# A change to a kernel

A Trainium2 kernel in raw Bass. Each change is traced through the code before it is run; then its result is given, and at the end why.

## The inputs

From the reference program:

~~~python
D_MODEL = 1024
BATCH = 1
SEQ = 512
DEPTH = 2
RG_WIDTH = 1024
RG_BLOCKS = 16
RG_BLOCK_DIM = RG_WIDTH // RG_BLOCKS
CONV_WIDTH = 4
RG_C = 8.0
SB_HEADS = 8
SB_HEAD_DIM = 64
SB_WIDTH = SB_HEADS * SB_HEAD_DIM
FOX_HEADS = 8
FOX_HEAD_DIM = 64
FOX_WIDTH = FOX_HEADS * FOX_HEAD_DIM
N_BRANCHES = 3
D_FF = 2816
Q_BLOCK = 128
N_SUBLAYERS = 3
EPS = 1e-6
IN_SIZES = (RG_WIDTH, RG_WIDTH, 3 * SB_WIDTH, 3 * FOX_WIDTH, FOX_HEADS, N_BRANCHES * D_MODEL)
N_IN = sum(IN_SIZES)
kernel_name = "hybrid_rglru_stickbreak_fox_macaron_adaln"
_drawn_inputs = setup_inputs
def setup_inputs(seed: int = 0) -> dict:
    key = jax.random.key(seed)
    ks = jax.random.split(key, 32)
    f32 = jnp.float32
    L, D = DEPTH, D_MODEL
    def nrm(k, shape, fan_in, mult=1.0):
        return jax.random.normal(k, shape, f32) * (mult * fan_in ** -0.5)
    def gain(k, shape):
        return 1.0 + 0.01 * jax.random.normal(k, shape, f32)
    def small(k, shape):
        return 0.01 * jax.random.normal(k, shape, f32)
    a_c = jax.random.uniform(ks[12], (L, RG_WIDTH), f32, 0.9, 0.999)
    a = a_c ** (1.0 / RG_C)
    rg_lam = jnp.log(a) - jnp.log1p(-a)
    return {
        "x": jax.random.normal(ks[0], (BATCH, SEQ, D), f32),
        "c": jax.random.normal(ks[1], (BATCH, D), f32),
        "ffn1_norm": gain(ks[2], (L, D)),
        "ffn1_w1": nrm(ks[3], (L, D, D_FF), D),
        "ffn1_w3": nrm(ks[4], (L, D, D_FF), D),
        "ffn1_w2": nrm(ks[5], (L, D_FF, D), D_FF),
        "mix_norm": gain(ks[6], (L, D)),
        "w_in": nrm(ks[7], (L, D, N_IN), D),
        "conv_w": nrm(ks[8], (L, CONV_WIDTH, RG_WIDTH), CONV_WIDTH),
        "conv_b": small(ks[9], (L, RG_WIDTH)),
        "rg_wa": nrm(ks[10], (L, RG_BLOCKS, RG_BLOCK_DIM, RG_BLOCK_DIM), RG_BLOCK_DIM),
        "rg_ba": small(ks[11], (L, RG_WIDTH)),
        "rg_wx": nrm(ks[13], (L, RG_BLOCKS, RG_BLOCK_DIM, RG_BLOCK_DIM), RG_BLOCK_DIM),
        "rg_bx": small(ks[14], (L, RG_WIDTH)),
        "rg_lam": rg_lam,
        "fox_bf": jax.random.uniform(ks[15], (L, FOX_HEADS), f32, 2.0, 5.0),
        "merge_b": small(ks[16], (L, N_BRANCHES * D)),
        "w_rg": nrm(ks[17], (L, RG_WIDTH, D), RG_WIDTH),
        "w_sb": nrm(ks[18], (L, SB_WIDTH, D), SB_WIDTH),
        "w_fox": nrm(ks[19], (L, FOX_WIDTH, D), FOX_WIDTH),
        "w_o": nrm(ks[20], (L, D, D), D),
        "ffn2_norm": gain(ks[21], (L, D)),
        "ffn2_w1": nrm(ks[22], (L, D, D_FF), D),
        "ffn2_w3": nrm(ks[23], (L, D, D_FF), D),
        "ffn2_w2": nrm(ks[24], (L, D_FF, D), D_FF),
        "ada_w": nrm(ks[25], (L, D, N_SUBLAYERS * 3 * D), D, 0.1),
        "ada_b": small(ks[26], (L, N_SUBLAYERS * 3 * D)),
        "final_norm": gain(ks[27], (D,)),
        "final_ada_w": nrm(ks[28], (D, 2 * D), D, 0.1),
        "final_ada_b": small(ks[29], (2 * D,)),
    }
def setup_inputs(seed=0):
    import zlib
    import numpy as np
    out = dict(_drawn_inputs(seed))
    spreads = {}
    factors = {'ffn1_norm': 8.0,
     'mix_norm': 7.141,
     'rg_ba': 40.046,
     'rg_bx': 32.16,
     'merge_b': 25.251,
     'ffn2_norm': 27.759,
     'final_norm': 39.027,
     'final_ada_b': 4.052,
     'conv_b': 5.665}
    for name, (base, spread) in spreads.items():
        noise = np.random.default_rng([zlib.crc32(name.encode()), seed]).standard_normal(out[name].shape)
        drawn = base * np.exp(spread * noise) if base else spread * noise
        out[name] = __import__('jax').numpy.asarray(drawn.astype(out[name].dtype))
    for name, factor in factors.items():
        out[name] = (out[name] * factor).astype(out[name].dtype)
    return out
~~~

## The kernel

This version passes the check below. Parts that the changes do not touch are left out, as marked.

~~~python
from contextlib import ExitStack
import concourse.bass as bass
from concourse import mybir
F32 = mybir.dt.float32
F32R = mybir.dt.float32r
ALU = mybir.AluOpType
ACT = mybir.ActivationFunctionType
AX = mybir.AxisListType
P = 128
D = 1024
T = 512
DEPTH = 2
DFF = 2816
KD = D // P
KF = DFF // P
UB = 8
HEADS = 8
PAIRS = HEADS
# ... lines 19 to 22 left out
FFN_UNITS = 2 * KF + KF * KD // UB
U_FFN = (0, FFN_UNITS + 88)
U_RG = FFN_UNITS
# ... lines 26 to 28 left out
UNITS = 2 * FFN_UNITS + 88
# ... lines 30 to 35 left out
V_CONVB, V_BA, V_BX, V_LAM = 128, 136, 144, 152
V_MERGEB = 160
V_FOXB = 184
NV = 185
# ... lines 40 to 48 left out
    def __init__(self, sem, per_layer, before=0):
        self.sem, self.per_layer, self.before = sem, per_layer, before
    def at(self, l, k):
        assert k + self.before > 0
        return l * self.per_layer + k + self.before
def trunk(nc, w_units, ada_w, vecs, wf, wab, c_rows, x_in, out):
    with ExitStack() as ctx:
        def sb(name, shape, dt=F32):
            return ctx.enter_context(nc.sbuf_tensor(name, shape, dt))
        def sig(name, per_layer=0, before=0):
            return Signal(ctx.enter_context(nc.semaphore(name)), per_layer, before)
        x = sb("x", [P, KD, T])
        h_hi = sb("h_hi", [P, KD, T], F32R)
        h_lo = sb("h_lo", [P, KD, T], F32R)
# ... lines 63 to 66 left out
        vec = sb("vec", [P, NV])
# ... lines 68 to 71 left out
        neg_sp = sb("neg_sp", [P, KD])
        pos_sp = sb("pos_sp", [P, KD])
# ... lines 74 to 77 left out
        one_col = sb("one_col", [P, 1])
# ... lines 79 to 87 left out
        wf_hi = sb("wf_hi", [P, KD, HEADS], F32R)
        wf_lo = sb("wf_lo", [P, KD, HEADS], F32R)
# ... lines 90 to 92 left out
        def at(name, offset, shape, dt=F32):
            size = 4
            for s in shape[1:]:
                size *= s
            assert offset + size <= ARENA, (name, offset + size)
            return nc.alloc_sbuf_tensor_at(name, shape, dt, offset=base + offset)
# ... lines 99 to 106 left out
        fin = [at(f"fin{i}", 4096 * i, [P, 2, T]) for i in range(KD // 2)]
        ya_hi = at("ya_hi", 0, [P, KD, T], F32R)
        ya_lo = at("ya_lo", 16384, [P, KD, T], F32R)
# ... lines 110 to 126 stand in the diff
        k_lo = at("k_lo", 71680, [P, T], F32R)
        v_hi = at("v_hi", 73728, [P, TT, 2 * P], F32R)
        v_lo = at("v_lo", 77824, [P, TT, 2 * P], F32R)
# ... lines 130 to 133 left out
        fx_a = at("fx_a", 98304, [HEADS, T])
        fx_b = at("fx_b", 100352, [HEADS, T])
        fx_c = at("fx_c", 106496, [HEADS, T])
# ... lines 137 to 141 left out
        bank = [ctx.enter_context(nc.psum_tensor(f"bank{i}", [P, T], F32)) for i in range(8)]
# ... lines 143 to 158 left out
        unit_done = sig("unit_done", UNITS)
# ... lines 160 to 178 left out
        down_done = sig("down_done", 2 * TILE_ENDS)
        wfh = sig("wfh", 1)
        wfl = sig("wfl", 1)
# ... lines 182 to 189 stand in the diff
        xal = sig("xal", KD)
        gelu_ready = sig("gelu_ready", KD)
        wabh = sig("wabh", KD)
        wabl = sig("wabl", KD)
        gates_done = sig("gates_done", KD)
        r_ready = sig("r_ready", KD)
        i_ready = sig("i_ready", KD)
        t_ready = sig("t_ready", KD)
        a_ready = sig("a_ready", KD)
        ix_ready = sig("ix_ready", KD)
        asq_ready = sig("asq_ready", KD)
        s_ready = sig("s_ready", KD)
        sqrt_ready = sig("sqrt_ready", KD)
        u_ready = sig("u_ready", KD)
        scan_ready = sig("scan_ready", KD)
        ya_ready = sig("ya_ready", KD)
        yah = sig("yah", KD)
        yal = sig("yal", KD)
        foxf_done = sig("foxf_done", 1)
        fx_step = sig("fx_step", 3)
        fx_act = sig("fx_act", 3)
# ... lines 211 to 216 left out
        vt_ready = sig("vt_ready", PAIRS)
# ... lines 218 to 247 left out
        def _(sp):
# ... lines 249 to 264 left out
            with sp.Fori(0, DEPTH) as l:
                for u in range(RAW, UNITS + RAW):
# ... lines 267 to 277 left out
                    if u == U_FFN[1] + 1:
                        sp.wait_ge(sg_ready.sem, sg_ready.at(l, 3 * KD))
                        sp.dma_start(vec[:, :], vecs[l + 1]).then_inc(vec_loaded.sem, 16)
                    if u == U_FFN[1] + 5:
                        sp.wait_ge(unit_done.sem, unit_done.at(l, U_WO + KD))
# ... lines 283 to 292 left out
        def _(gp):
# ... lines 294 to 308 left out
            def lo(l, u):
                gp.wait_ge(unit_hi.sem, unit_hi.at(l, u + 1))
                s = u % RING
                nc.gpsimd.tensor_tensor(w_lo[s][:, :, :], raw[u % RAW][:, :, :], w_hi[s][:, :, :].bitcast(F32),
                                        ALU.subtract).then_inc(unit_lo.sem, 1)
            def wab_lo_part(l, c):
                gp.wait_ge(wabh.sem, wabh.at(l, c + 1))
                nc.gpsimd.tensor_tensor(wab_lo[c % 2][:, :, :], wab_raw[:, c, :, :],
                                        wab_hi[c % 2][:, :, :].bitcast(F32), ALU.subtract).then_inc(wabl.sem, 1)
# ... lines 318 to 325 stand in the diff
        def _(act):
            A = nc.scalar.activation
            def tick(l, u):
                n = u + AHEAD
                slot = n % RAW
                act.wait_ge(raw_loaded[slot].sem, raw_loaded[slot].at(l, 16 * (n // RAW + 1)))
                if n >= RING:
                    act.wait_ge(unit_done.sem, unit_done.at(l, n - RING + 1))
                A(w_hi[n % RING][:, :, :], raw[slot][:, :, :], ACT.Copy).then_inc(unit_hi.sem, 1)
            def square(l, m, n):
# ... lines 336 to 340 left out
                A(sq_hi[n % 2][:, :], tmp[n % 2][:, :], ACT.Copy).then_inc(sqh_ready.sem, 1)
            def norm(l, m):
                nc.scalar.preload_act_table_set("natural_log_exp_and_others")
                act.wait_ge(sumsq.sem, sumsq.at(l, 8 * m + 8))
                A(rstd[:, :], bank[BS][:, :], ACT.Ln, bias=eps_col[:, 0:1], scale=1.0 / D).then_inc(ln_ready.sem, 1)
                act.wait_ge(ln_ready.sem, ln_ready.at(l, m + 1))
                A(rstd[:, :], rstd[:, :], ACT.Exp, scale=-0.5).then_inc(rstd_ready.sem, 1)
            def h_round(l, m, group):
                act.wait_ge(nscale_set.sem, nscale_set.at(l, m + 1))
                for k in range(KD):
# ... lines 351 to 354 left out
                    A(tmp[2 + k % 2][:, :], tmp[k % 2][:, :], ACT.Identity,
                      bias=mod[:, 24 * group + k:24 * group + k + 1],
                      scale=nscale[:, group, k:k + 1]).then_inc(hf_ready.sem, 1)
                    A(h_hi[:, k, :], tmp[k % 2][:, :], ACT.Identity, bias=mod[:, 24 * group + k:24 * group + k + 1],
                      scale=nscale[:, group, k:k + 1]).then_inc(hh_ready.sem, 1)
            def ffn(l, s):
                u0 = U_FFN[s]
                for f in range(KF):
                    tick(l, u0 + 2 * f)
                    tick(l, u0 + 2 * f + 1)
                    if f:
                        g_round(l, s, f - 1)
                    act.wait_ge(unit_done.sem, unit_done.at(l, u0 + 2 * f + 2))
# ... lines 368 to 370 left out
                tick(l, u0 + 2 * KF)
                g_round(l, s, KF - 1)
                u = 2 * KF + 1
                for n in range(KD):
                    while u < 2 * KF + ((n + 1) * KF + UB - 1) // UB:
                        tick(l, u0 + u)
# ... lines 377 to 379 left out
            def g_round(l, s, f):
                act.wait_ge(g_ready.sem, g_ready.at(l, s * KF + f + 1))
# ... lines 382 to 431 stand in the diff
                A(q_hi[:, :], bank[QKV_BANK(p, 0)][:, :], ACT.Copy, scale=HD ** -0.5).then_inc(qh.sem, 1)
            def k_round(l, p):
                u = U_QKV + 3 * p + 1
                tick(l, u)
                act.wait_ge(unit_done.sem, unit_done.at(l, u + 1))
                A(k_hi[:, :], bank[QKV_BANK(p, 1)][:, :], ACT.Copy).then_inc(kh.sem, 1)
            def v_copy(l, p):
                u = U_QKV + 3 * p + 2
                tick(l, u)
# ... lines 441 to 448 stand in the diff
                if p:
                    act.wait_ge(pv_head.sem, pv_head.at(l, 2 * p))
# ... lines 451 to 453 left out
                for e in range(2):
                    i = A(v_hi[:, :, e * (P + HD):e * (P + HD) + HD], src[:, :, e, :], ACT.Copy)
                i.then_inc(vh.sem, 1)
            def sb_1(l, p, e):
# ... lines 458 to 460 left out
                for c, (o, w) in enumerate(CHUNK):
                    act.wait_ge(z_done.sem, z_done.at(l, 3 * n + c + 1))
                    A(e_f[e][:, o:o + w], bank[ZB[e][c]][:, 0:w], ACT.Abs).then_inc(abs_ready.sem, 1)
                act.wait_ge(abs_ready.sem, abs_ready.at(l, 3 * n + 3))
                A(e_f[e][:, :], e_f[e][:, :], ACT.Exp, scale=-1.0).then_inc(exp_ready.sem, 1)
                act.wait_ge(exp_ready.sem, exp_ready.at(l, n + 1))
                A(e_f[e][:, :], e_f[e][:, :], ACT.Ln, bias=one_col[:, 0:1]).then_inc(lnp_ready.sem, 1)
            def sb_2(l, p, e):
                n = 2 * p + e
                for c, (o, w) in enumerate(CHUNK):
                    act.wait_ge(suf_done.sem, suf_done.at(l, 3 * n + 3))
                    A(e_f[e][:, o:o + w], bank[ZB[e][c]][:, 0:w], ACT.Exp).then_inc(w_ready.sem, 1)
            def fx_1(l, p, e):
                n = 2 * (p - 4) + e
                act.wait_ge(max_ready.sem, max_ready.at(l, TT * n + TT))
                for i in range(TT):
                    b, o = FX_AT[i]
                    A(e_f[e][:, 512 * b + o:512 * b + o + P * (i + 1)], bank[ZB[e][b]][:, o:o + P * (i + 1)], ACT.Exp,
                      bias=negmax[:, e, i:i + 1], accum_out=psums[:, e, i:i + 1]).then_inc(p_ready.sem, 1)
            def fx_2(l, p, e):
                n = 2 * (p - 4) + e
                act.wait_ge(suf_done.sem, suf_done.at(l, 6 * p + 3 * e + 3))
                for c, (o, w) in enumerate(CHUNK):
                    A(e_hi[e][:, o:o + w], bank[ZB[e][c]][:, 0:w], ACT.Copy).then_inc(ph.sem, 1)
            def y_round(l, p):
                act.wait_ge(pv_head.sem, pv_head.at(l, 2 * p + 2))
                if p == 0:
                    act.wait_ge(yal.sem, yal.at(l, KD))
                A(yb_hi[:, p, :], bank[7][:, :], ACT.Copy).then_inc(ybh.sem, 1)
            def merge(l, n):
                u = U_MERGE + 5 * n
                for g in range(3):
                    tick(l, u + g)
                    act.wait_ge(unit_done.sem, unit_done.at(l, u + g + 1))
                    if n:
                        act.wait_ge(mx_step.sem, mx_step.at(l, 5 * n))
                    A(sg[g][:, :], bank[g][:, :], ACT.Sigmoid,
                      bias=vec[:, V_MERGEB + 8 * g + n:V_MERGEB + 8 * g + n + 1]).then_inc(sg_ready.sem, 1)
# ... lines 499 to 501 left out
                A(mx_hi[:, n, :], mx[:, :], ACT.Copy).then_inc(mxh.sem, 1)
# ... lines 503 to 505 left out
            for dst, src in ((ident_r, ident[:, :]), (ntri_r, tmp[0][:, 128:256]), (nones_r, tmp[0][:, 0:128]),
                             (ones_r, tmp[0][:, 256:384]), (mask_sb, tmp[1][:, 128:256]),
                             (mask_fx, tmp[1][:, 256:384])):
                A(dst[:, :], src, ACT.Copy).then_inc(consts_v.sem, 1)
            A(pick[:, :], ident[:, 0:HEADS], ACT.Copy).then_inc(consts_v.sem, 1)
            act.wait_ge(consts_v.sem, 9)
            A(pick[QUAD:2 * QUAD, :], ident[QUAD:2 * QUAD, QUAD:QUAD + HEADS], ACT.Copy).then_inc(consts_v.sem, 1)
# ... lines 513 to 516 left out
            for u in range(-AHEAD, 0):
                tick(0, u)
            norm(0, -1)
            with act.Fori(0, DEPTH) as l:
                h_round(l, -1, 0)
                nc.scalar.preload_act_table_set("silu_and_others")
                ffn(l, 0)
                norm(l, 0)
                h_round(l, 0, 1)
                act.wait_ge(wf_loaded.sem, wf_loaded.at(l, 16))
# ... lines 527 to 550 stand in the diff
                    v_round(l, p)
                    if p + 1 < PAIRS:
                        first(l, p, 1)
# ... lines 554 to 564 left out
                nc.scalar.preload_act_table_set("sigmoid_and_others")
                for n in range(KD):
                    merge(l, n)
                for n in range(KD):
                    tick(l, U_WO + n)
# ... lines 570 to 579 left out
            for k in range(KD):
                act.wait_ge(xr_ready.sem, xr_ready.at(DEPTH, k + 1))
                A(fin[k // 2][:, k % 2, :], fin[k // 2][:, k % 2, :], ACT.Identity, bias=mod[:, k:k + 1],
                  scale=nscale[:, 0, k:k + 1]).then_inc(fin_ready.sem, 1)
        @block.vector
        def _(dve):
# ... lines 586 to 626 left out
            def ffn(l, s):
# ... lines 628 to 630 left out
                def gl(f):
                    dve.wait_ge(gh_ready.sem, gh_ready.at(l, s * KF + f + 1))
                    V.tensor_tensor(g_lo[:, f, :], tmp[2 + f % 2][:, :], g_hi[:, f, :].bitcast(F32),
                                    ALU.subtract).then_inc(gl_ready.sem, 1)
                for f in range(KF):
# ... lines 636 to 641 left out
                    V.tensor_tensor(tmp[2 + f % 2][:, :], tmp[f % 2][:, :], bank[2 * (f % 2) + 1][:, :],
                                    ALU.mult).then_inc(g_ready.sem, 1)
# ... lines 644 to 656 left out
                for n in range(KD):
                    if n in INSIDE:
                        dve.wait_ge(down_done.sem, down_done.at(l, s * TILE_ENDS + INSIDE.index(n) + 1))
                    else:
                        dve.wait_ge(unit_done.sem, unit_done.at(l, u0 + 2 * KF + (n + 1) * KF // UB))
# ... lines 662 to 670 left out
            def rg_1(l, c):
                s = c % 2
                dve.wait_ge(xa0_ready.sem, xa0_ready.at(l, c + 1))
# ... lines 674 to 708 stand in the diff
                    i.then_inc(sp_step.sem, 1)
                    n[0] += 1
                    dve.wait_ge(sp_step.sem, sp_step.at(l, n[0]))
                lam = vec[:, V_LAM:V_LAM + 8]
                step(V.scalar_tensor_tensor(out=spc[:, 0, :], in0=lam, scalar=-1.0, in1=lam, op0=ALU.mult,
# ... lines 714 to 716 left out
                step(V.tensor_scalar(spc[:, 2, :], e, 2.0, None, ALU.add))
                step(V.reciprocal(spc[:, 2, :], spc[:, 2, :]))
                step(V.tensor_tensor(spc[:, 2, :], spc[:, 2, :], e, ALU.mult))
                step(V.tensor_tensor(spc[:, 3, :], spc[:, 2, :], spc[:, 2, :], ALU.mult))
                step(V.tensor_scalar(spc[:, 4, :], spc[:, 3, :], 1.0 / 15, None, ALU.mult))
                for d in (13, 11, 9, 7, 5, 3):
                    step(V.scalar_tensor_tensor(out=spc[:, 4, :], in0=spc[:, 4, :], scalar=1.0 / d,
                                                in1=spc[:, 3, :], op0=ALU.add, op1=ALU.mult))
                step(V.scalar_tensor_tensor(out=spc[:, 4, :], in0=spc[:, 4, :], scalar=1.0, in1=spc[:, 2, :],
                                            op0=ALU.add, op1=ALU.mult))
                step(V.tensor_scalar(spc[:, 5, :], lam, -1.0, 0.0, ALU.mult, ALU.max))
                V.scalar_tensor_tensor(out=spc[:, 0, :], in0=spc[:, 4, :], scalar=2.0, in1=spc[:, 5, :],
                                       op0=ALU.mult, op1=ALU.add).then_inc(sp_exp.sem, 1)
                dve.wait_ge(sp_exp.sem, sp_exp.at(l, 2))
                V.tensor_scalar(neg_sp[:, :], spc[:, 0, :], -8.0, None, ALU.mult).then_inc(sp_set.sem, 1)
                V.tensor_scalar(pos_sp[:, :], spc[:, 0, :], 8.0, None, ALU.mult).then_inc(sp_set.sem, 1)
            def forget_1(l):
                dve.wait_ge(foxf_done.sem, foxf_done.at(l, 1))
                b = vec[0:HEADS, V_FOXB:V_FOXB + 1]
                V.tensor_scalar(fx_a[:, :], bank[7][0:HEADS, :], b, None, ALU.add).then_inc(fx_step.sem, 1)
            def forget_2(l):
                dve.wait_ge(fx_act.sem, fx_act.at(l, 1))
                V.memset(decay[:, :].bitcast(F32), 0.0).then_inc(nch.sem, 1)
                V.tensor_scalar(fx_a[:, :], fx_a[:, :], -1.0, 0.0, ALU.mult, ALU.max).then_inc(fx_step.sem, 1)
                dve.wait_ge(fx_step.sem, fx_step.at(l, 2))
                dve.wait_ge(fx_act.sem, fx_act.at(l, 3))
                V.tensor_tensor_scan(fx_c[:, :], fx_a[:, :], fx_b[:, :], 0.0, ALU.add, ALU.add)\
                    .then_inc(fx_step.sem, 1)
                dve.wait_ge(fx_step.sem, fx_step.at(l, 3))
                dve.wait_ge(nch.sem, nch.at(l, 1))
                V.tensor_copy(decay[0:HEADS, :], fx_c[:, :]).then_inc(nch.sem, 1)
                dve.wait_ge(nch.sem, nch.at(l, 2))
                V.tensor_tensor(decay[QUAD:QUAD + HEADS, :], fx_c[:, :], decay[0:HEADS, :].bitcast(F32),
                                ALU.subtract).then_inc(ncl.sem, 1)
# ... lines 751 to 811 left out
            def y_rest(l, p):
                dve.wait_ge(ybh.sem, ybh.at(l, p + 1))
                V.tensor_tensor(yb_lo[:, p, :], bank[7][:, :], yb_hi[:, p, :].bitcast(F32),
                                ALU.subtract).then_inc(ybl.sem, 1)
            def merge(l, n):
# ... lines 817 to 821 left out
                dve.wait_ge(unit_done.sem, unit_done.at(l, u + 4))
                V.tensor_tensor(mx[:, :], sg[0][:, :], bank[3][:, :], ALU.mult).then_inc(mx_step.sem, 1)
                dve.wait_ge(unit_done.sem, unit_done.at(l, u + 5))
                for g in (1, 2):
                    V.tensor_tensor(sg[g][:, :], sg[g][:, :], bank[3 + g][:, :], ALU.mult).then_inc(mx_step.sem, 1)
                dve.wait_ge(mx_step.sem, mx_step.at(l, m0 + 2))
                V.tensor_tensor(mx[:, :], mx[:, :], sg[1][:, :], ALU.add).then_inc(mx_step.sem, 1)
                dve.wait_ge(mx_step.sem, mx_step.at(l, m0 + 4))
                V.tensor_tensor(mx[:, :], mx[:, :], sg[2][:, :], ALU.add).then_inc(mx_step.sem, 1)
                dve.wait_ge(mxh.sem, mxh.at(l, n + 1))
                V.tensor_tensor(mx_lo[:, n, :], mx[:, :], mx_hi[:, n, :].bitcast(F32),
                                ALU.subtract).then_inc(mxl.sem, 1)
            V.memset(eps_col[:, :], EPS).then_inc(consts_v.sem, 1)
            V.memset(one_col[:, :], 1.0).then_inc(consts_v.sem, 1)
            dve.wait_ge(silu_c.sem, 1)
            dve.wait_ge(vec_loaded.sem, 16)
            def ada_tile_0(a):
                g, i = divmod(a, G0)
                dve.wait_ge(ada0_loaded[g].sem, 16)
                V.tensor_tensor_reduce(ada0[g][:, i, :], ada0[g][:, i, :], c_act[:, :], 1.0, 0.0, ALU.mult, ALU.add,
# ... lines 842 to 849 left out
            with dve.Fori(0, DEPTH) as l:
                h_tiles(l, -1)
                ffn(l, 0)
                h_tiles(l, 0)
                gate_col(l, 1, 1, 1.0)
# ... lines 855 to 872 stand in the diff
                for p in range(PAIRS):
                    if p < 4:
# ... lines 875 to 893 left out
                for n in range(KD):
                    dve.wait_ge(unit_done.sem, unit_done.at(l, U_WO + n + 1))
# ... lines 896 to 900 left out
            for k in range(KD):
                V.tensor_tensor(fin[k // 2][:, k % 2, :], x[:, k, :], rstd[:, :], ALU.mult).then_inc(xr_ready.sem, 1)
        @block.tensor
        def _(pe):
            def mm3(o, wh, wl, xh, xl, start, stop):
                nc.tensor.matmul(o, wh, xh, start=start, stop=False, skip_group_check=True)
                nc.tensor.matmul(o, wh, xl, start=False, stop=False, skip_group_check=True)
                return nc.tensor.matmul(o, wl, xh, start=False, stop=stop, skip_group_check=True)
# ... lines 909 to 914 left out
            def pair(l, u, b0, b1, hi, lo, ready=None, first=0):
                pe.wait_ge(unit_lo.sem, unit_lo.at(l, u + 2))
                for k in range(KD):
                    if ready:
                        pe.wait_ge(ready.sem, ready.at(l, first + k + 1))
                    for j, b in ((0, b0), (1, b1)):
# ... lines 921 to 923 left out
                        if k == KD - 1:
                            i.then_inc(unit_done.sem, 1)
# ... lines 926 to 931 left out
            def ffn(l, s):
# ... lines 933 to 938 left out
                for b in range(KD * KF):
# ... lines 940 to 948 left out
                    i = mm3(bank[4 + n % 2][:, :], w_hi[sl][:, j, :], w_lo[sl][:, j, :], g_hi[:, k, :], g_lo[:, k, :],
                            k == 0, k == KF - 1)
                    if j == UB - 1:
                        i.then_inc(unit_done.sem, 1)
# ... lines 953 to 956 left out
                            sum_squares(l, 2 * s, n - 1)
                sum_squares(l, 2 * s, KD - 1)
# ... lines 959 to 977 stand in the diff
                if p == 4 and e == 0:
                    pe.wait_ge(ncl.sem, ncl.at(l, 1))
# ... lines 980 to 985 left out
                for i in order:
                    b, o = (SB_AT if p < 4 else FX_AT)[i]
                    begins = o == 0
                    if p < 4:
                        w = T - P * i
                        dst = bank[ZB[e][b]][:, o:o + w]
                        mm3(dst, k_hi[r, P * i:P * i + P], k_lo[r, P * i:P * i + P], q_hi[r, P * i:T],
# ... lines 993 to 1032 left out
            def values(l, p, e):
# ... lines 1034 to 1039 left out
                for j in range(TT):
# ... lines 1041 to 1043 left out
                    i = mm3(bank[7][:, P * j:T], v_hi[:, j, e * P:e * P + P], v_lo[:, j, e * P:e * P + P],
                            e_hi[e][:, src], e_lo[e][:, src], e == 0 and j == 0, False)
                i.then_inc(pv_head.sem, 1)
            def turn_v(l, p):
# ... lines 1048 to 1061 stand in the diff
            pe.wait_ge(consts_v.sem, 10)
            for n in range(KD):
                sum_squares(0, -1, n)
# ... lines 1065 to 1086 stand in the diff
                    nxt = p + 1 < PAIRS
                    middle = suffix if p < 4 else turn
                    scores(l, p, 0)
                    scores(l, p, 1)
                    turn_v(l, p)
                    if nxt:
# ... lines 1093 to 1095 left out
                    if nxt:
# ... lines 1097 to 1099 left out
                    if nxt:
                        qkv(l, p + 1, 2)
                pe.wait_ge(pl.sem, pl.at(l, 3 * HEADS))
                for n in range(KD):
# ... lines 1104 to 1108 left out
                    if n == 0:
                        pe.wait_ge(yal.sem, yal.at(l, KD))
# ... lines 1111 to 1120 left out
                    i.then_inc(unit_done.sem, 1)
# ... lines 1122 to 1210 left out
~~~

## The check

Each version is built for the chip and then run in the instruction-level simulator with its race detector on. The run must end, and the outputs must be finite and agree with the reference within bounds. A version can fail by a data race, a semaphore race, a deadlock, NaN or inf, wrong values, a read of memory that it has not written, or a refusal by the build. The simulator fills memory that was never written with NaN and refuses most reads of bytes that still belong to an earlier tile.

## Change 1, to the kernel above

~~~diff
--- before.py
+++ after.py
@@ -110,17 +110,16 @@
         yb_hi = at("yb_hi", 32768, [P, KD, T], F32R)
         yb_lo = at("yb_lo", 49152, [P, KD, T], F32R)
         xa = [at(f"xa{i}", 32768 + 2048 * i, [P, T]) for i in range(2)]
-        gel = [at(f"gel{i}", 36864 + 2048 * i, [P, T]) for i in range(2)]
-        xa_hi = at("xa_hi", 40960, [P, T], F32R)
-        xa_lo = at("xa_lo", 43008, [P, T], F32R)
-        gr = at("gr", 45056, [P, T])
-        gi = at("gi", 47104, [P, T])
-        gt = at("gt", 49152, [P, T])
-        wab_raw = at("wab_raw", 51200, [P, KD, 2, P])
-        wab_hi = [at(f"wab_hi{i}", 59392 + 1024 * i, [P, 2, P], F32R) for i in range(2)]
-        wab_lo = [at(f"wab_lo{i}", 61440 + 1024 * i, [P, 2, P], F32R) for i in range(2)]
-        asq = at("asq", 63488, [P, T])
-        xs = at("xs", 108544, [P, T + 4])
+        gel = [at(f"gel{i}", 36864 + 2048 * i, [P, T]) for i in range(4)]
+        gr = [at(f"gr{i}", 45056 + 2048 * i, [P, T]) for i in range(2)]
+        gi = [at(f"gi{i}", 49152 + 2048 * i, [P, T]) for i in range(2)]
+        gt = [at(f"gt{i}", 53248 + 2048 * i, [P, T]) for i in range(2)]
+        wab_raw = at("wab_raw", 57344, [P, KD, 2, P])
+        wab_hi = [at(f"wab_hi{i}", 65536 + 1024 * i, [P, 2, P], F32R) for i in range(2)]
+        wab_lo = [at(f"wab_lo{i}", 67584 + 1024 * i, [P, 2, P], F32R) for i in range(2)]
+        xa_hi = [at(f"xa_hi{i}", 69632 + 2048 * i, [P, T], F32R) for i in range(2)]
+        xa_lo = [at(f"xa_lo{i}", 73728 + 2048 * i, [P, T], F32R) for i in range(2)]
+        asq = [at(f"asq{i}", 77824 + 2048 * i, [P, T]) for i in range(2)]
         q_hi = at("q_hi", 65536, [P, T], F32R)
         q_lo = at("q_lo", 67584, [P, T], F32R)
         k_hi = at("k_hi", 69632, [P, T], F32R)
@@ -182,8 +181,6 @@
         sp_step = sig("sp_step", 14)
         sp_exp = sig("sp_exp", 2)
         sp_set = sig("sp_set", 2)
-        xs_zero = sig("xs_zero", 1)
-        xs_ready = sig("xs_ready", KD)
         xa0_ready = sig("xa0_ready", KD)
         conv = sig("conv", 3 * KD)
         xah = sig("xah", KD)
@@ -318,8 +315,8 @@
             with gp.Fori(0, DEPTH) as l:
                 for u in range(UNITS):
                     lo(l, u)
-                    if U_RG + 4 <= u < U_RG + 4 + 2 * KD and (u - U_RG) % 2 == 0:
-                        wab_lo_part(l, (u - U_RG - 4) // 2)
+                    if U_RG + 3 <= u < U_RG + 3 + 2 * KD and (u - U_RG) % 2 == 1:
+                        wab_lo_part(l, (u - U_RG - 3) // 2)
             for u in range(AHEAD):
                 lo(DEPTH, u)
         @block.scalar
@@ -382,50 +379,63 @@
                 A(g_hi[:, f, :], tmp[2 + f % 2][:, :], ACT.Copy).then_inc(gh_ready.sem, 1)
             def rg_1(l, c):
                 u = U_RG + 2 * c
-                tick(l, u)
+                if c % 2 or c == 0:
+                    tick(l, u)
                 act.wait_ge(unit_done.sem, unit_done.at(l, u + 1))
-                if c:
-                    act.wait_ge(conv.sem, conv.at(l, 3 * c))
-                if c == 0:
-                    act.wait_ge(xs_zero.sem, xs_zero.at(l, 1))
-                A(xs[:, 3:T + 3], bank[2 * (c % 2)][:, :], ACT.Copy).then_inc(xs_ready.sem, 1)
                 if c >= 2:
                     act.wait_ge(ix_ready.sem, ix_ready.at(l, c - 1))
                 A(xa[c % 2][:, :], bank[2 * (c % 2)][:, :], ACT.Identity, bias=vec[:, V_CONVB + c:V_CONVB + c + 1],
                   scale=vec[:, V_CONVW + 24 + c:V_CONVW + 25 + c]).then_inc(xa0_ready.sem, 1)
                 tick(l, u + 1)
-                act.wait_ge(unit_done.sem, unit_done.at(l, u + 2))
-                if c >= 2:
-                    act.wait_ge(yal.sem, yal.at(l, c - 1))
-                A(gel[c % 2][:, :], bank[2 * (c % 2) + 1][:, :], ACT.Gelu_apprx_tanh).then_inc(gelu_ready.sem, 1)
                 if c == 0:
                     act.wait_ge(wab_loaded.sem, wab_loaded.at(l, 16))
                 if c >= 2:
                     act.wait_ge(gates_done.sem, gates_done.at(l, c - 1))
                 A(wab_hi[c % 2][:, :, :], wab_raw[:, c, :, :], ACT.Copy).then_inc(wabh.sem, 1)
-            def rg_2(l, c):
+                act.wait_ge(unit_done.sem, unit_done.at(l, u + 2))
+                if c >= 4:
+                    act.wait_ge(yal.sem, yal.at(l, c - 3))
+                A(gel[c % 4][:, :], bank[2 * (c % 2) + 1][:, :], ACT.Gelu_apprx_tanh).then_inc(gelu_ready.sem, 1)
+            def rg_2(l, c0, nxt):
+                both = (c0, c0 + 1)
+                tick(l, U_RG + 2 * c0 + 4)
                 nc.scalar.preload_act_table_set("sigmoid_and_others")
-                act.wait_ge(gates_done.sem, gates_done.at(l, c + 1))
-                if c:
-                    act.wait_ge(scan_ready.sem, scan_ready.at(l, c))
-                A(gr[:, :], bank[4][:, :], ACT.Sigmoid, bias=vec[:, V_BA + c:V_BA + c + 1]).then_inc(r_ready.sem, 1)
-                A(gi[:, :], bank[5][:, :], ACT.Sigmoid, bias=vec[:, V_BX + c:V_BX + c + 1]).then_inc(i_ready.sem, 1)
-                nc.scalar.preload_act_table_set("exp_and_others")
-                act.wait_ge(r_ready.sem, r_ready.at(l, c + 1))
-                if c == 0:
-                    act.wait_ge(sp_set.sem, sp_set.at(l, 2))
-                if c:
-                    act.wait_ge(ya_ready.sem, ya_ready.at(l, c))
-                A(gt[:, :], gr[:, :], ACT.Tanh, scale=pos_sp[:, c:c + 1]).then_inc(t_ready.sem, 1)
-                act.wait_ge(t_ready.sem, t_ready.at(l, c + 1))
-                A(gr[:, :], gr[:, :], ACT.Exp, scale=neg_sp[:, c:c + 1]).then_inc(a_ready.sem, 1)
-                act.wait_ge(s_ready.sem, s_ready.at(l, c + 1))
-                A(gt[:, :], gt[:, :], ACT.Sqrt).then_inc(sqrt_ready.sem, 1)
-                act.wait_ge(ya_ready.sem, ya_ready.at(l, c + 1))
-                A(ya_hi[:, c, :], gel[c % 2][:, :], ACT.Copy).then_inc(yah.sem, 1)
+                for c in both:
+                    s, b = c % 2, 4 + 2 * (c % 2)
+                    act.wait_ge(gates_done.sem, gates_done.at(l, c + 1))
+                    if c >= 2:
+                        act.wait_ge(scan_ready.sem, scan_ready.at(l, c - 1))
+                    A(gr[s][:, :], bank[b][:, :], ACT.Sigmoid, bias=vec[:, V_BA + c:V_BA + c + 1])\
+                        .then_inc(r_ready.sem, 1)
+                    A(gi[s][:, :], bank[b + 1][:, :], ACT.Sigmoid, bias=vec[:, V_BX + c:V_BX + c + 1])\
+                        .then_inc(i_ready.sem, 1)
+                for c in both:
+                    if c == 0:
+                        act.wait_ge(sp_set.sem, sp_set.at(l, 2))
+                    act.wait_ge(r_ready.sem, r_ready.at(l, c + 1))
+                    if c >= 2:
+                        act.wait_ge(ya_ready.sem, ya_ready.at(l, c - 1))
+                    A(gt[c % 2][:, :], gr[c % 2][:, :], ACT.Tanh, scale=pos_sp[:, c:c + 1]).then_inc(t_ready.sem, 1)
+                nc.scalar.preload_act_table_set("natural_log_exp_and_others")
+                for c in both:
+                    act.wait_ge(t_ready.sem, t_ready.at(l, c + 1))
+                    A(gr[c % 2][:, :], gr[c % 2][:, :], ACT.Exp, scale=neg_sp[:, c:c + 1]).then_inc(a_ready.sem, 1)
+                if c0 == 0:
+                    act.wait_ge(fx_step.sem, fx_step.at(l, 1))
+                    A(fx_b[:, :], fx_a[:, :], ACT.Abs).then_inc(fx_act.sem, 1)
+                    act.wait_ge(fx_act.sem, fx_act.at(l, 1))
+                    A(fx_b[:, :], fx_b[:, :], ACT.Exp, scale=-1.0).then_inc(fx_act.sem, 1)
+                    act.wait_ge(fx_act.sem, fx_act.at(l, 2))
+                    A(fx_b[:, :], fx_b[:, :], ACT.Ln, bias=one_col[0:HEADS, 0:1]).then_inc(fx_act.sem, 1)
+                nc.scalar.preload_act_table_set("sqrt_and_others")
+                for c in both:
+                    act.wait_ge(s_ready.sem, s_ready.at(l, c + 1))
+                    A(gt[c % 2][:, :], gt[c % 2][:, :], ACT.Sqrt).then_inc(sqrt_ready.sem, 1)
+                nc.scalar.preload_act_table_set(nxt)
             def q_round(l, p):
                 u = U_QKV + 3 * p
-                tick(l, u)
+                if p:
+                    tick(l, u)
                 act.wait_ge(unit_done.sem, unit_done.at(l, u + 1))
                 if p:
                     act.wait_ge(z_done.sem, z_done.at(l, 6 * p))
@@ -441,8 +451,6 @@
                 act.wait_ge(unit_done.sem, unit_done.at(l, u + 1))
                 if p:
                     act.wait_ge(vt_done.sem, vt_done.at(l, p))
-                if p == 0:
-                    act.wait_ge(conv.sem, conv.at(l, 3 * KD))
                 A(vt[:, :], bank[QKV_BANK(p, 2)][:, :], ACT.Copy).then_inc(vt_ready.sem, 1)
             def v_round(l, p):
                 act.wait_ge(vt_done.sem, vt_done.at(l, p + 1))
@@ -527,24 +535,14 @@
                 A(wf_hi[:, :, :], wf_raw[:, :, :], ACT.Copy).then_inc(wfh.sem, 1)
                 act.wait_ge(sp_step.sem, sp_step.at(l, 1))
                 A(spc[:, 1, :], spc[:, 0, :], ACT.Exp).then_inc(sp_exp.sem, 1)
-                rg_1(l, 0)
-                rg_1(l, 1)
-                nc.scalar.preload_act_table_set("natural_log_exp_and_others")
-                act.wait_ge(fx_step.sem, fx_step.at(l, 1))
-                A(fx_b[:, :], fx_a[:, :], ACT.Abs).then_inc(fx_act.sem, 1)
-                act.wait_ge(fx_act.sem, fx_act.at(l, 1))
-                A(fx_b[:, :], fx_b[:, :], ACT.Exp, scale=-1.0).then_inc(fx_act.sem, 1)
-                act.wait_ge(fx_act.sem, fx_act.at(l, 2))
-                A(fx_b[:, :], fx_b[:, :], ACT.Ln, bias=one_col[0:HEADS, 0:1]).then_inc(fx_act.sem, 1)
-                rg_2(l, 0)
-                for c in range(2, KD):
+                nc.scalar.preload_act_table_set("gelu_apprx_tanh_and_others")
+                for c in range(0, KD, 2):
                     rg_1(l, c)
-                    rg_2(l, c - 1)
+                    rg_1(l, c + 1)
+                    rg_2(l, c, "gelu_apprx_tanh_and_others" if c + 2 < KD else "natural_log_exp_and_others")
                 q_round(l, 0)
-                rg_2(l, KD - 1)
                 k_round(l, 0)
                 v_copy(l, 0)
-                nc.scalar.preload_act_table_set("natural_log_exp_and_others")
                 for p in range(PAIRS):
                     first, second = (sb_1, sb_2) if p < 4 else (fx_1, fx_2)
                     first(l, p, 0)
@@ -674,35 +672,45 @@
                 for j in range(3):
                     if j:
                         dve.wait_ge(conv.sem, conv.at(l, 3 * c + j))
-                    V.scalar_tensor_tensor(out=xa[s][:, :], in0=xs[:, j:j + T],
+                    V.scalar_tensor_tensor(out=xa[s][:, 3 - j:T], in0=bank[2 * s][:, 0:T - 3 + j],
                                            scalar=vec[:, V_CONVW + 8 * j + c:V_CONVW + 8 * j + c + 1],
-                                           in1=xa[s][:, :], op0=ALU.mult, op1=ALU.add).then_inc(conv.sem, 1)
+                                           in1=xa[s][:, 3 - j:T], op0=ALU.mult, op1=ALU.add).then_inc(conv.sem, 1)
                 dve.wait_ge(conv.sem, conv.at(l, 3 * c + 3))
-                if c:
-                    dve.wait_ge(gates_done.sem, gates_done.at(l, c))
-                V.tensor_copy(xa_hi[:, :], xa[s][:, :]).then_inc(xah.sem, 1)
+                if c >= 2:
+                    dve.wait_ge(gates_done.sem, gates_done.at(l, c - 1))
+                V.tensor_copy(xa_hi[s][:, :], xa[s][:, :]).then_inc(xah.sem, 1)
                 dve.wait_ge(xah.sem, xah.at(l, c + 1))
-                V.tensor_tensor(xa_lo[:, :], xa[s][:, :], xa_hi[:, :].bitcast(F32), ALU.subtract).then_inc(xal.sem, 1)
-            def rg_2(l, c):
-                s = c % 2
-                dve.wait_ge(i_ready.sem, i_ready.at(l, c + 1))
-                V.tensor_tensor(gi[:, :], gi[:, :], xa[s][:, :], ALU.mult).then_inc(ix_ready.sem, 1)
-                dve.wait_ge(a_ready.sem, a_ready.at(l, c + 1))
-                V.tensor_tensor(asq[:, :], gr[:, :], gr[:, :], ALU.mult).then_inc(asq_ready.sem, 1)
-                dve.wait_ge(asq_ready.sem, asq_ready.at(l, c + 1))
-                V.scalar_tensor_tensor(out=gt[:, :], in0=asq[:, :], scalar=1.0, in1=gt[:, :], op0=ALU.add,
-                                       op1=ALU.mult).then_inc(s_ready.sem, 1)
-                dve.wait_ge(ix_ready.sem, ix_ready.at(l, c + 1))
-                dve.wait_ge(sqrt_ready.sem, sqrt_ready.at(l, c + 1))
-                V.tensor_tensor(gi[:, :], gt[:, :], gi[:, :], ALU.mult).then_inc(u_ready.sem, 1)
-                dve.wait_ge(u_ready.sem, u_ready.at(l, c + 1))
-                V.tensor_tensor_scan(gt[:, :], gr[:, :], gi[:, :], 0.0, ALU.mult, ALU.add).then_inc(scan_ready.sem, 1)
-                dve.wait_ge(scan_ready.sem, scan_ready.at(l, c + 1))
-                dve.wait_ge(gelu_ready.sem, gelu_ready.at(l, c + 1))
-                V.tensor_tensor(gel[s][:, :], gel[s][:, :], gt[:, :], ALU.mult).then_inc(ya_ready.sem, 1)
-                dve.wait_ge(yah.sem, yah.at(l, c + 1))
-                V.tensor_tensor(ya_lo[:, c, :], gel[s][:, :], ya_hi[:, c, :].bitcast(F32),
-                                ALU.subtract).then_inc(yal.sem, 1)
+                V.tensor_tensor(xa_lo[s][:, :], xa[s][:, :], xa_hi[s][:, :].bitcast(F32),
+                                ALU.subtract).then_inc(xal.sem, 1)
+            def rg_2(l, c0):
+                both = (c0, c0 + 1)
+                for c in both:
+                    dve.wait_ge(i_ready.sem, i_ready.at(l, c + 1))
+                    V.tensor_tensor(gi[c % 2][:, :], gi[c % 2][:, :], xa[c % 2][:, :], ALU.mult)\
+                        .then_inc(ix_ready.sem, 1)
+                for c in both:
+                    s = c % 2
+                    dve.wait_ge(a_ready.sem, a_ready.at(l, c + 1))
+                    V.tensor_tensor(asq[s][:, :], gr[s][:, :], gr[s][:, :], ALU.mult).then_inc(asq_ready.sem, 1)
+                    dve.wait_ge(asq_ready.sem, asq_ready.at(l, c + 1))
+                    V.scalar_tensor_tensor(out=gt[s][:, :], in0=asq[s][:, :], scalar=1.0, in1=gt[s][:, :], op0=ALU.add,
+                                           op1=ALU.mult).then_inc(s_ready.sem, 1)
+                for c in both:
+                    s, g = c % 2, c % 4
+                    dve.wait_ge(ix_ready.sem, ix_ready.at(l, c + 1))
+                    dve.wait_ge(sqrt_ready.sem, sqrt_ready.at(l, c + 1))
+                    V.tensor_tensor(gi[s][:, :], gt[s][:, :], gi[s][:, :], ALU.mult).then_inc(u_ready.sem, 1)
+                    dve.wait_ge(u_ready.sem, u_ready.at(l, c + 1))
+                    V.tensor_tensor_scan(gt[s][:, :], gr[s][:, :], gi[s][:, :], 0.0, ALU.mult, ALU.add)\
+                        .then_inc(scan_ready.sem, 1)
+                    dve.wait_ge(scan_ready.sem, scan_ready.at(l, c + 1))
+                    dve.wait_ge(gelu_ready.sem, gelu_ready.at(l, c + 1))
+                    V.tensor_tensor(gel[g][:, :], gel[g][:, :], gt[s][:, :], ALU.mult).then_inc(ya_ready.sem, 1)
+                    dve.wait_ge(ya_ready.sem, ya_ready.at(l, c + 1))
+                    V.tensor_copy(ya_hi[:, c, :], gel[g][:, :]).then_inc(yah.sem, 1)
+                    dve.wait_ge(yah.sem, yah.at(l, c + 1))
+                    V.tensor_tensor(ya_lo[:, c, :], gel[g][:, :], ya_hi[:, c, :].bitcast(F32),
+                                    ALU.subtract).then_inc(yal.sem, 1)
             def softplus_lambda(l):
                 n = [0]
                 def step(i):
@@ -855,18 +863,16 @@
                 dve.wait_ge(wfh.sem, wfh.at(l, 1))
                 V.tensor_tensor(wf_lo[:, :, :], wf_raw[:, :, :], wf_hi[:, :, :].bitcast(F32),
                                 ALU.subtract).then_inc(wfl.sem, 1)
-                V.memset(xs[:, 0:3], 0.0).then_inc(xs_zero.sem, 1)
                 softplus_lambda(l)
-                rg_1(l, 0)
-                rg_1(l, 1)
-                forget_1(l)
-                forget_2(l)
-                rg_2(l, 0)
-                for c in range(2, KD):
+                for c in range(0, KD, 2):
                     rg_1(l, c)
-                    rg_2(l, c - 1)
+                    if c == 0:
+                        forget_1(l)
+                    rg_1(l, c + 1)
+                    rg_2(l, c)
+                    if c == 0:
+                        forget_2(l)
                 q_rest(l, 0)
-                rg_2(l, KD - 1)
                 k_rest(l, 0)
                 V.memset(v_hi[:, :, :].bitcast(F32), 0.0).then_inc(v_zero.sem, 1)
                 V.memset(v_lo[:, :, :].bitcast(F32), 0.0).then_inc(v_zero.sem, 1)
@@ -959,19 +965,23 @@
             def gates(l, c):
                 pe.wait_ge(xal.sem, xal.at(l, c + 1))
                 pe.wait_ge(wabl.sem, wabl.at(l, c + 1))
-                if c:
-                    pe.wait_ge(i_ready.sem, i_ready.at(l, c))
+                if c == 1:
+                    pe.wait_ge(fx_step.sem, fx_step.at(l, 1))
+                if c >= 2:
+                    pe.wait_ge(i_ready.sem, i_ready.at(l, c - 1))
                 for j in range(2):
-                    i = mm3(bank[4 + j][:, :], wab_hi[c % 2][:, j, :], wab_lo[c % 2][:, j, :], xa_hi[:, :],
-                            xa_lo[:, :], True, True)
+                    i = mm3(bank[4 + 2 * (c % 2) + j][:, :], wab_hi[c % 2][:, j, :], wab_lo[c % 2][:, j, :],
+                            xa_hi[c % 2][:, :], xa_lo[c % 2][:, :], True, True)
                 i.then_inc(gates_done.sem, 1)
             def scores(l, p, e):
                 r = slice(HD * e, HD * e + HD)
                 n = 2 * p + e
                 if p == 0:
-                    pe.wait_ge(i_ready.sem, i_ready.at(l, KD))
-                    pe.wait_ge(gelu_ready.sem, gelu_ready.at(l, KD))
-                    pe.wait_ge(vt_ready.sem, vt_ready.at(l, 1))
+                    if e == 0:
+                        pe.wait_ge(i_ready.sem, i_ready.at(l, KD))
+                    else:
+                        pe.wait_ge(gelu_ready.sem, gelu_ready.at(l, KD))
+                        pe.wait_ge(vt_ready.sem, vt_ready.at(l, 1))
                 if e == 0:
                     pe.wait_ge(ql.sem, ql.at(l, p + 1))
                     pe.wait_ge(kl.sem, kl.at(l, p + 1))
@@ -1048,14 +1058,15 @@
                 pe.wait_ge(vt_ready.sem, vt_ready.at(l, p + 1))
                 if p:
                     pe.wait_ge(ybl.sem, ybl.at(l, p))
-                if p == 0:
-                    pe.wait_ge(fx_step.sem, fx_step.at(l, 1))
                 for j in range(TT):
                     i = nc.tensor.transpose(bank[7][:, P * j:P * j + P], vt[:, P * j:P * j + P], ident[:, :])
                 i.then_inc(vt_done.sem, 1)
             def qkv(l, p, j):
                 if p == 0:
-                    pe.wait_ge((xa0_ready, gelu_ready, xa0_ready)[j].sem, (xa0_ready, gelu_ready, xa0_ready)[j].at(l, KD - (j < 2)))
+                    if j == 1:
+                        pe.wait_ge(gelu_ready.sem, gelu_ready.at(l, KD - 1))
+                    else:
+                        pe.wait_ge(conv.sem, conv.at(l, 3 * (KD - 1 + j // 2)))
                 else:
                     pe.wait_ge((vt_ready, ql, kl)[j].sem, (vt_ready, ql, kl)[j].at(l, p + (0 if j == 0 else 1)))
                 unit(l, U_QKV + 3 * p + j, bank[QKV_BANK(p, j)][:, :], h_hi, h_lo)
@@ -1065,22 +1076,22 @@
             with pe.Fori(0, DEPTH) as l:
                 ffn(l, 0)
                 pair(l, U_RG, 0, 1, h_hi, h_lo, hl_ready, 8)
+                pe.wait_ge(wfl.sem, wfl.at(l, 1))
+                for k in range(KD):
+                    i = mm3(bank[7][0:HEADS, :], wf_hi[:, k, :], wf_lo[:, k, :], h_hi[:, k, :], h_lo[:, k, :], k == 0,
+                            k == KD - 1)
+                i.then_inc(foxf_done.sem, 1)
                 for c in range(1, KD):
                     if c >= 2:
-                        pe.wait_ge(xa0_ready.sem, xa0_ready.at(l, c - 1))
+                        pe.wait_ge(conv.sem, conv.at(l, 3 * (c - 1)))
                     unit(l, U_RG + 2 * c, bank[2 * (c % 2)][:, :], h_hi, h_lo)
                     if c >= 2:
                         pe.wait_ge(gelu_ready.sem, gelu_ready.at(l, c - 1))
                     unit(l, U_RG + 2 * c + 1, bank[2 * (c % 2) + 1][:, :], h_hi, h_lo)
-                    if c == 1:
-                        pe.wait_ge(wfl.sem, wfl.at(l, 1))
-                        for k in range(KD):
-                            i = mm3(bank[7][0:HEADS, :], wf_hi[:, k, :], wf_lo[:, k, :], h_hi[:, k, :],
-                                    h_lo[:, k, :], k == 0, k == KD - 1)
-                        i.then_inc(foxf_done.sem, 1)
-                    gates(l, c - 1)
+                    if c % 2:
+                        gates(l, c - 1)
+                        gates(l, c)
                 qkv(l, 0, 0)
-                gates(l, KD - 1)
                 qkv(l, 0, 1)
                 qkv(l, 0, 2)
                 for p in range(PAIRS):
~~~

### Trace

1. Hunks in order.
   - Arena: `xs` goes. `gel` becomes four slots; `gr`, `gi`, `gt`, `xa_hi`, `xa_lo` and `asq` become pairs; `wab_*` move.
   - Semaphores: `xs_zero` and `xs_ready` go.
   - GpSimd: `wab_lo_part(c)` moves from unit U_RG+4+2c to U_RG+3+2c.
   - ACT: `rg_1` loses the xs copy, `rg_2` handles chunk pairs, the ticks shift, and the forget-gate activations move inside `rg_2`. `v_copy` loses its conv wait.
   - DVE: the convolution reads PSUM, `ya_hi` is written here, and `forget_1`/`forget_2` move.
   - PE: gates use banks 4-7 in pairs, foxf is earlier, and the waits of `scores`, `turn_v` and `qkv` change.

2. Arena bytes.
   - xa 32768-36864, gel to 45056, gr to 49152, gi to 53248, gt to 57344.
   - wab_raw is 8*2*128*4 = 8192, to 65536. wab_hi to 67584, wab_lo to 69632, xa_hi to 73728, xa_lo to 77824, asq to 81920.
   - No two of these overlap. ya ends at 32768.
   - New aliases: wab_hi/q_hi, wab_lo/q_lo, xa_hi[0]/k_hi, xa_hi[1]/k_lo, xa_lo/v_hi, asq/v_lo.

3. Can q, k or v be written while an alias is still read?
   - ACT writes q_hi after `rg_2(6)`, which waited `gates_done.at(l, 8)`. PE had then finished with wab_hi, and gates had waited `wabl`, so GpSimd had finished too. k_hi over xa_hi[0] has the same cover, since gates also waited `xal`.
   - DVE writes q_lo, k_lo and v_hi after `i_ready.at(l, 8)`, which ACT raises after `gates_done` 8.
   - v_lo over asq: the last asq read raised `s_ready`, ACT answered with `sqrt_ready`, and DVE waited for it.
   - Ordered in each case. wab_raw stays inside yb_lo's range as before; its load wait is in left-out lines.

4. Convolution. `out=xa[s][:, 3 - j:T], in0=bank[2 * s][:, 0:T - 3 + j]`.
   - j=0: 509 outputs from column 3, inputs 0-508. j=1: 510 from column 2. j=2: 511 from column 1.
   - This is out[t] += w_j*in[t-3+j] with implicit zeros, the same as the zero-padded xs.
   - One PSUM tensor and one SBUF tensor are legal for VectorE, as the Trainium skill's PSUM page limits it to one PSUM tensor input; offsets are fp32-aligned. Each later j waits for `conv`.

5. Can PE overwrite the bank under the convolution? At c=2 PE waits `conv.at(l, 3)`, all three steps of chunk 0. At c=7 it waits 18, chunk 5 complete. The odd bank waits `gelu_ready` c-1, chunk c-2. ACT's read of bank 2s precedes DVE's through `xa0_ready`, so ACT and DVE do not meet in that bank. For qkv, j=0 waits 3*7 = 21 (chunk 6), j=1 gelu 7, j=2 waits 3*8 = 24 (chunk 7). These match the banks the old waits named.

6. Slot reuse, chunk c against c-2.
   - xa: `ix_ready` c-1; the ix product is the last reader.
   - xa_hi/xa_lo: `gates_done` c-1. The DVE subtract that reads xa_hi precedes gates through `xal`.
   - wab_hi: `gates_done` c-1. wab_lo follows `wabh`.
   - gr and gi: `scan_ready` c-1; the scan reads both last.
   - gt: `ya_ready` c-1; the gel product reads it last.
   - gel at c=4: `yal.at(l, 1)`, chunk 0's last read.
   - asq: ordered through sqrt_ready of c-2.
   The counts agree with the last reader in every row.

7. Same-engine dependencies inside `rg_2`.
   - ACT: Tanh waits `r_ready`; the in-place Exp waits `t_ready`; Sqrt waits `s_ready`.
   - DVE: the product into gi waits `ix_ready` and `sqrt_ready`; the scan waits `u_ready`; gel waits `scan_ready`; the new `V.tensor_copy(ya_hi...)` waits `ya_ready`, and the subtract waits `yah`.
   - `s_ready`'s stt reads gt after `a_ready`, issued after `t_ready`. DVE is now the only writer of `yah`, so no second producer appears.

8. Gate banks. Chunk 0 uses 4,5 and chunk 1 uses 6,7. Bank 7 holds foxf until forget_1 reads it; gates(1) waits `fx_step.at(l, 1)`, raised by that read. gates(2) waits `i_ready` 1, gates(7) waits 6; ACT's r read precedes the i read on a strict FIFO. turn_v's dropped wait is subsumed, and `scores(l,0,0)` waits `i_ready` 8 first, covering bank 7.

9. `scores` at p=0: e=0 drops gelu 8 and vt 1. Is a ZB[0] bank still read? ZB and QKV_BANK are in left-out lines. The split (gates' reads for e=0; gelu and vt for e=1) fits ZB[0] within 4-6, but the printed lines do not settle it.

10. Ticks. c=0 gives 0,1; c=1 gives 2,3; `rg_2(0)` gives 4; c=2 gives 5; c=3 gives 6,7; `rg_2(2)` gives 8; the last pair ends 13 (c=6), 14,15 (c=7), then `rg_2(6)` gives 16. 88 = 16+24+40+8 puts U_QKV at U_RG+16, so `q_round(0)` rightly skips its tick. Each tick occurs once and in order.

11. Could GpSimd deadlock?
   - Part c stands after lo(U_RG+2c+3), and waits wabh(c), which needs `unit_done` of U_RG+2c; that unit's lo is already done. For c≥2 it also needs gates(c-2), whose parts are earlier in the queue.
   - gates(c0+1) needs lo(2c0+5), so tick 2c0+5-AHEAD; even with AHEAD=1 that is tick 2c0+4, issued before `rg_2` waits for gates. Part 7 at offset 17 needs at most tick 16, likewise before the wait.
   - Moving wab_hi ahead of the gelu wait makes wabh earlier.

12. PE, ACT and DVE around the forget gate.
   - PE's foxf waits `wfl`, which DVE raises from ACT's wf_hi; neither needs units past the first pair.
   - DVE: rg_1(0), forget_1 (foxf_done), rg_1(1), rg_2(0), forget_2. PE issues units 2,3 after foxf, needing no DVE step of chunk 1.
   - ACT's `rg_2(0)` waits fx_step 1, raised before DVE's rg_1(1). DVE's rg_2(0) needs a_ready and sqrt_ready, neither depending on forget_2. forget_2 then finds fx_act 3.
   - PE unit 4 needs conv 3; gates(2) needs rg_1(2), after rg_2(0) on both engines. No cycle.

13. Removed waits: v_copy's conv wait guarded xs, whose bytes at 108544 are no longer used under that name. y_round still waits `yal` 8 before covering xa, gel and gr. yb_lo covers gi, gt and wab_raw; DVE follows through `ybh`.

14. Table sets: Tanh lies in the sigmoid set, Exp and Ln in the natural-log set, and Copy, Identity and Abs are filler, as the Trainium skill's ScalarE page says. The skill lists gelu_apprx_tanh as a separate set, but does not give the exact spelling the preload call accepts.

15. Weighing. No printed line yields a race, a cycle or a wrong value. The riskiest new access is DVE's read of the conv bank against PE's next unit, closed by `pe.wait_ge(conv.sem, conv.at(l, 3 * (c - 1)))`. The remaining doubt is ZB's split in `scores` and the wab_raw load's wait, both unseen. The forecast is a pass.

Verdict before the run: it passes the check (chance of passing: 83 in 100).

### Result

The version passed the check.

## Why change 1 passed

A near version failed with a data race:

~~~text
RaceCondition: Single-core race (core 0)
WRITE(asq_99) without proper synchronization with prior op READ(asq_99) which is DVE instruction #287, but this WRITE is only synchronized with DVE instructions through #286.
Prior Instruction I-6895 : DVE TensorScalarPtr wait:S[asq_ready]>=R[DVE_tmp_6862] out=[dt.float32@gt0_88_set:[[512, 128], [1, 512]]] in=[dt.float32@asq_99_set:[[512, 128], [1, 512]], 1, dt.float32@gt0_88_set:[[512, 128], [1, 512]]] op0=AluOpType.add reverse0=False op1=AluOpType.mult reverse1=False apply_transpose=False is_tensor_scalar_addr=False is_scalar_tensor_tensor=True is_tensor_tensor_scan=False negate_second_output=False  update:S[s_ready]++1
[cut]
~~~

From that version to this one:

~~~diff
--- before.py
+++ after.py
@@ -120,5 +120,5 @@
         xa_hi = [at(f"xa_hi{i}", 69632 + 2048 * i, [P, T], F32R) for i in range(2)]
         xa_lo = [at(f"xa_lo{i}", 73728 + 2048 * i, [P, T], F32R) for i in range(2)]
-        asq = at("asq", 77824, [P, T])
+        asq = [at(f"asq{i}", 77824 + 2048 * i, [P, T]) for i in range(2)]
         q_hi = at("q_hi", 65536, [P, T], F32R)
         q_lo = at("q_lo", 67584, [P, T], F32R)
@@ -692,7 +692,7 @@
                     s = c % 2
                     dve.wait_ge(a_ready.sem, a_ready.at(l, c + 1))
-                    V.tensor_tensor(asq[:, :], gr[s][:, :], gr[s][:, :], ALU.mult).then_inc(asq_ready.sem, 1)
+                    V.tensor_tensor(asq[s][:, :], gr[s][:, :], gr[s][:, :], ALU.mult).then_inc(asq_ready.sem, 1)
                     dve.wait_ge(asq_ready.sem, asq_ready.at(l, c + 1))
-                    V.scalar_tensor_tensor(out=gt[s][:, :], in0=asq[:, :], scalar=1.0, in1=gt[s][:, :], op0=ALU.add,
+                    V.scalar_tensor_tensor(out=gt[s][:, :], in0=asq[s][:, :], scalar=1.0, in1=gt[s][:, :], op0=ALU.add,
                                            op1=ALU.mult).then_inc(s_ready.sem, 1)
                 for c in both:
~~~

The easiest place to break was the middle loop of DVE's `rg_2`, which now squares chunk c0+1 directly after the `scalar_tensor_tensor` of chunk c0. Between them DVE waits only on `a_ready`, raised by ACT's Exp, which says nothing about that read.

The near version had one `asq`. Its message names the prior read as I-6895, `in=[dt.float32@asq_99_set`, output `gt0_88`, hence an even chunk. The write was synchronized through DVE #286 while the read is #287. The writer's text is cut; likely it is the odd chunk's `V.tensor_tensor(asq[:, :], gr[s]...`. `asq_ready` orders only the square before its own read.

With `asq[s]` the two chunks of a pair use different bytes. A slot returns two chunks later, after DVE waited `sqrt_ready.at(l, c + 1)`; ACT's Sqrt had waited `s_ready`, which that read increments. In the original kernel this chain ran for every chunk before the next square, so one buffer sufficed.

The deciding rule, from the message: DVE queue order alone does not order a write after an earlier DVE read. The Trainium skill's VectorE page measures same-engine read-after-write only; this write-after-read on a chip is not run.

The trace in hindsight. The forecast was right. Steps 2 and 6 decided the near version's point: step 2 lays out `asq` as a pair without overlap, and step 6 orders reuse two chunks later through `sqrt_ready`. Neither spells out the square of c0+1 beside the read of c0, though separate slots close it.

Recounted: convolution widths 509, 510, 511; `conv` 3, 18, 21, 24; ticks through 16; `asq` end 81920.

Step 9 rested on left-out `ZB` and `QKV_BANK`, step 3 on the unseen `wab_raw` load wait, and step 14 on the unstated spelling of a set name. The pass settles these for the simulator and build only.

To carry over. When a per-chunk chain is regrouped into stages over a pair of chunks, check each scratch buffer left single: a wait that ordered its next write after its last read may now come after that write.
